# A change to a kernel

A Trainium2 kernel in Tile for eight cores. Each change is traced through the code before it is run; then its result is given, and at the end why.

## The inputs

From the reference program:

~~~python
D_MODEL = 1024
BATCH = 1
SEQ = 512
DEPTH = 2
GRID_W = 64
CTX_LEN = 256
HEAD_DIM = 64
ROPE_BASE = 10000.0
NORM_EPS = 1e-6
NEG_INF = -1e30
Q_BLOCK = 128
DIFF_HEADS = 4
DIFF_WIDTH = DIFF_HEADS * 2 * HEAD_DIM
NA_HEADS = 8
NA_WIDTH = NA_HEADS * HEAD_DIM
NA_MAX_ROWS = 8
NA_COLS = 16
AB_Q_COLS = DIFF_WIDTH + NA_WIDTH
AB_IN = 3 * DIFF_WIDTH + 3 * NA_WIDTH
AB_OUT = DIFF_WIDTH + NA_WIDTH
GQA_HEADS = 16
GQA_KV_HEADS = 4
GQA_GROUP = GQA_HEADS // GQA_KV_HEADS
SWA_WINDOW = 128
C_Q_COLS = GQA_HEADS * HEAD_DIM
C_KV_COLS = GQA_KV_HEADS * HEAD_DIM
C_IN = C_Q_COLS + 2 * C_KV_COLS
FFN_HIDDEN = (8 * D_MODEL + 3 * 256 - 1) // (3 * 256) * 256
N_EVEN = (DEPTH + 1) // 2
N_ODD = DEPTH // 2
kernel_name = "hybrid_diffattn_natten_swa_prefix_trunk"
_drawn_inputs = setup_float32
def setup_float32(seed: int = 0) -> dict:
    key = jax.random.key(0)
    ks = jax.random.split(key, 19)
    nrm = lambda k, shape, std: jax.random.normal(k, shape, jnp.float32) * std
    D = D_MODEL
    return {
        'x': nrm(ks[0], (BATCH, SEQ, D), 1.0),
        'c': nrm(ks[1], (BATCH, D), 1.0),
        'ctx': nrm(ks[2], (BATCH, CTX_LEN, D), 1.0),
        'c_ctx': nrm(ks[3], (D,), 1.0),
        'ada_w': nrm(ks[4], (DEPTH, D, 6 * D), 0.5 * D ** -0.5),
        'ada_b': nrm(ks[5], (DEPTH, 6 * D), 0.02),
        'norm_g': 1.0 + nrm(ks[6], (DEPTH, 2, D), 0.01),
        'w_in_ab': nrm(ks[7], (N_EVEN, D, AB_IN), D ** -0.5),
        'w_out_ab': nrm(ks[8], (N_EVEN, AB_OUT, D), AB_OUT ** -0.5),
        'diff_lambda': nrm(ks[9], (N_EVEN, 4, HEAD_DIM), 0.1),
        'diff_sub_g': 1.0 + nrm(ks[10], (N_EVEN, 2 * HEAD_DIM), 0.01),
        'na_rpb': nrm(ks[11], (N_EVEN, NA_HEADS, 2 * NA_MAX_ROWS - 1, 2 * NA_COLS - 1), 0.1),
        'w_in_c': nrm(ks[12], (N_ODD, D, C_IN), D ** -0.5),
        'w_out_c': nrm(ks[13], (N_ODD, C_Q_COLS, D), C_Q_COLS ** -0.5),
        'attn_sinks': nrm(ks[14], (N_ODD, GQA_HEADS), 0.5),
        'ffn_w1': nrm(ks[15], (DEPTH, D, FFN_HIDDEN), D ** -0.5),
        'ffn_w3': nrm(ks[16], (DEPTH, D, FFN_HIDDEN), D ** -0.5),
        'ffn_w2': nrm(ks[17], (DEPTH, FFN_HIDDEN, D), FFN_HIDDEN ** -0.5),
        'final_g': 1.0 + nrm(ks[18], (D,), 0.01),
    }
def setup_float32(seed=0):
    import zlib
    import numpy as np
    out = dict(_drawn_inputs(seed))
    spreads = {}
    factors = {'norm_g': 8.0,
     'diff_lambda': 8.0,
     'diff_sub_g': 21.95,
     'na_rpb': 8.0,
     'attn_sinks': 8.0,
     'final_g': 32.686}
    for name, (base, spread) in spreads.items():
        noise = np.random.default_rng([zlib.crc32(name.encode()), seed]).standard_normal(out[name].shape)
        drawn = base * np.exp(spread * noise) if base else spread * noise
        out[name] = jnp.asarray(drawn.astype(out[name].dtype))
    for name, factor in factors.items():
        out[name] = (out[name] * factor).astype(out[name].dtype)
    return out
def setup_inputs():
    return {k: jnp.asarray(v).astype(jnp.bfloat16) for k, v in setup_float32(0).items()}
~~~

## The kernel

This version passes the check below. Parts that the changes do not touch are left out, as marked.

~~~python
import math
import ml_dtypes
import numpy as np
import concourse.bass as bass
from concourse import mybir
from concourse.kernels.custom_comms.mesh import (
    tile_mesh_allgather_device,
    tile_mesh_alltoall_device,
)
AF = mybir.ActivationFunctionType
OP = mybir.AluOpType
AX = mybir.AxisListType
F32, F16, BF = mybir.dt.float32, mybir.dt.float16, mybir.dt.bfloat16
F32R = mybir.dt.float32r
CORES = ("core_a", "core_b", "hbm")
G = [list(range(8))]
EPS = 1e-6
NEG = -1e30
NX, NC_, NT = 512, 256, 768
LAM_INIT = 0.8 - 0.6 * math.exp(0.0)
HID = 352
KROWS = (128, 128, 96)
def input_shard_spec():
    return {
        "ada_w": (None, CORES, None),
        "c": (None, CORES),
        "c_ctx": (CORES,),
        "na_rpb": (None, CORES, None, None),
        "attn_sinks": (None, CORES),
        "ffn_w1": (None, None, CORES),
        "ffn_w3": (None, None, CORES),
    }
# ... lines 33 to 46 left out
def _na_mask():
    qc = np.arange(64)
    cs = np.clip(qc - 8, 0, 48)
    kc = np.arange(64)
    ok = (kc[None, :] >= cs[:, None]) & (kc[None, :] < cs[:, None] + 16)
    m = np.where(ok, 0.0, NEG).astype(np.float32)
    return np.concatenate([m, m], 0)
XR = {"x1_x": "xr0", "x2_0x": "xr1", "x3": "xr0", "x2_1x": "xr1"}
SHUF = [(i ^ 16) for i in range(32)]
def kernel(tc, ins, outs):
    nc = tc.nc
    V, S, P, T = nc.vector, nc.scalar, nc.gpsimd, nc.tensor
    dma = nc.sync.dma_start
    pid = nc.sync.partition_id()
# ... lines 61 to 74 left out
    ) as psB, tc.tile_pool(
        name="dr", bufs=1, space=bass.MemoryType.DRAM
    ) as dr, tc.manual_schedule():
        def big(name="S"):
            return psA.tile([128, 1024], F32, name=name, tag="S")
        def bank(name, shape, dt=F32):
            return psB.tile(shape, dt, name=name, tag="B")
        def run(gen):
            for _ in gen:
                pass
        def warm(n):
            ps = bank("warm", [128, 512])
            for _ in range(n):
                T.matmul(ps[:], lhsT=onesb, rhs=cbf[:, 0:512], start=True, stop=True)
        class Queue:
            def __init__(self):
                self.q = []
            def add(self, *gens):
                self.q.extend(gens)
            def step(self):
                while self.q:
                    try:
                        next(self.q[0])
                        return
                    except StopIteration:
                        self.q.pop(0)
            def drain(self):
                while self.q:
                    run(self.q.pop(0))
        bulk = []
        def after(inst, other):
            tc.add_manual_dep(
                inst.ins,
                other.ins.name,
                mybir.DependencyInfo(
                    mybir.DependencyClass.Sync, mybir.DependencyReason.DATA
                ),
                reason="paced load",
            )
        def ld(out, in_, gap=3, gate=None):
            d = dma(out=out, in_=in_)
            if gate is not None:
                after(d, gate)
            if len(bulk) >= gap:
                after(d, bulk[-gap])
            bulk.append(d)
        sdma = S.dma_start
        ccol = sb.tile([128, 2], BF, name="ccol")
        sdma(out=ccol[:, 0:1], in_=ins["c"].rearrange("a b -> b a"))
        sdma(out=ccol[:, 1:2], in_=ins["c_ctx"].rearrange("(a b) -> a b", b=1))
        cbf = sb.tile([128, 576], BF, name="cbf")
# ... lines 126 to 133 left out
        par1 = sb.tile([128, 128], BF, name="par1")
        par2 = sb.tile([9, 128], BF, name="par2")
        adaA = sb.tile([128, 2048], BF, name="adaA", tag="adaA")
        ld(adaA[:], ins["ada_w"][0, :, 0:2048])
        xtok = sb.tile([128, 6, 1024], BF, name="xtok", tag="A")
# ... lines 139 to 154 left out
        Wt = sb.tile([128, 8, 448], BF, name="Wt", tag="Wt")
        win = ins["w_in_ab"][0].rearrange("(t p) c -> p t c", p=128)
        for dst, off in ((0, 0), (64, 1024), (128, 512), (192, 2048), (384, 2560)):
# ... lines 158 to 163 left out
        rope = sb.tile([128, 1024], F32, name="rope")
        ld(rope[:], d_rope[:, :])
        cosT, sinT = rope[:, 0:512], rope[:, 512:1024]
        idh = sb.tile([128, 128], F16, name="idh")
        dma(out=idh[:], in_=d_h[:, :])
        rpb = dr.tile([64, 640], BF, name="rpb")
        zpad = sb.tile([64, 640], BF, name="zpad", tag="gsc")
# ... lines 171 to 177 left out
        lam = sb.tile([128, 256], BF, name="lam")
# ... lines 179 to 182 left out
        own = sb.tile([96, 1024], BF, name="own", tag="own")
# ... lines 184 to 186 left out
        TT = sb.tile([128, 14, 64], BF, name="TT")
# ... lines 188 to 197 left out
        adaB = sb.tile([128, 4096], BF, name="adaB", tag="adaBC")
        for i in range(2):
            ld(adaB[:, i * 2048 : i * 2048 + 2048], ins["ada_w"][0, :, 2048 + i * 2048 : 4096 + i * 2048])
        def load_wout(l, gate=None):
            w = sb.tile([128, 8, 1024], BF, name=f"wout{l}", tag="wout")
            src = ins["w_out_ab" if l == 0 else "w_out_c"][0].rearrange(
                "(t p) d -> p t d", p=128
            )
            for i in range(0, 8, 2):
                ld(w[:, i : i + 2], src[:, i : i + 2], 2, gate)
            return w
        def load_w13(l):
            w = sb.tile([128, 2, 8, HID], BF, name=f"w13_{l}", tag="w13")
            for k, nm in enumerate(("ffn_w1", "ffn_w3")):
                src = ins[nm][l].rearrange("(t p) d -> p t d", p=128)
                for i in range(0, 8, 4):
                    ld(w[:, k, i : i + 4], src[:, i : i + 4], 3)
            return w
        def load_w2(l, ts, gate=None):
            src = ins["ffn_w2"][l].rearrange("(r j) d -> j r d", r=8)
            for t in ts:
                w = sb.tile([128, 8, 1024], BF, name=f"w2_{l}_{t}", tag="ABC"[t])
                for i in range(0, 8, 2):
                    ld(
                        w[0 : KROWS[t], i : i + 2],
                        src[t * 128 : t * 128 + KROWS[t], i : i + 2],
                        2,
                        gate,
                    )
                w2[l][t] = w
        sink = sb.tile([1, 2], BF, name="sink")
# ... lines 229 to 232 left out
        eps = sb.tile([128, 1], F32, name="eps")
        V.memset(eps[:], EPS)
        th = sb.tile([128, 2], F32, name="th")
        S.activation(th[:], ccol[:], AF.Exp, scale=-1.0)
        sc = sb.tile([128, 2], F32, name="sc")
# ... lines 238 to 240 left out
        s4 = sb.tile([128, 4], F16, name="s4")
        V.tensor_copy(s4[:, 0:2], sc[:])
        V.tensor_tensor(s4[:, 2:4], sc[:], s4[:, 0:2], OP.subtract)
        def mods_send(w, nm, name):
            ps = bank("mod_ps", [128, 2, nm, 2])
            for m in range(nm):
                T.matmul(
                    ps[:, :, m, :],
                    lhsT=w[:, m * 128 : (m + 1) * 128],
                    rhs=s4[:].rearrange("p (h x) -> p h x", h=2),
                    start=True,
                    stop=True,
                )
                if m % 8 == 7:
                    yield
            part = sb.tile([128, 4 * nm], F32, name=f"modp_{name}", tag="modp")
            V.tensor_copy(part[:], ps[:].rearrange("p h m x -> p (h m x)"))
            allp = sb.tile([128, 8, 4 * nm], F32, name=f"moda_{name}", tag="moda")
            tile_mesh_allgather_device(
                tc, allp[:], part[:], "R p f -> S p R f", replica_groups=G, stream="m"
            )
            mod_parts[name] = allp
            yield
        def mods_recv(m0, nm, l, name):
            allp = mod_parts[name]
            out = sb.tile([128, nm, 2], F32, name=f"mod_{name}")
            b = PT1[:, l * 48 + m0 : l * 48 + m0 + nm]
            av = allp[:].rearrange("p r (h m x) -> p m x r h", h=2, x=2)
            for lo in range(0, nm, 16):
                sl = slice(lo, lo + 16)
                for x in range(2):
                    V.tensor_reduce(
                        out[:, sl, x], av[:, sl, x], axis=AX.XY, op=OP.add
                    )
                V.tensor_tensor(
                    out[:, sl],
                    out[:, sl],
                    b[:, sl].unsqueeze(2).to_broadcast([128, 16, 2]),
                    OP.add,
                )
                yield
            mod_out[name] = out
        mod_parts, mod_out = {}, {}
        def gscale(mod, m, l, n, name):
            g = sb.tile([128, 8, 2], F32, name=f"gs_{name}")
            V.scalar_tensor_tensor(
                g[:],
                mod[:, m : m + 8, :],
                1.0,
                PT1[:, 96 + (l * 2 + n) * 8 : 104 + (l * 2 + n) * 8]
                .unsqueeze(2)
                .to_broadcast([128, 8, 2]),
                OP.add,
                OP.mult,
            )
            return g
        I32 = mybir.dt.int32
        def rsqrt(out, ps, n, mul, tg):
            v = wk.tile([128, n], F32, name="rv", tag="rv" + tg, bufs=1)
# ... lines 300 to 306 left out
            t = wk.tile([128, n], F32, name="rn", tag="rn" + tg, bufs=1)
# ... lines 308 to 314 left out
        def rsqrt_act(out, ps, n, mul, tg):
            v = wk.tile([128, n], F32, name="rv", tag="rv" + tg, bufs=1)
            S.activation(v[:], ps, AF.Ln, scale=mul, bias=eps[:])
            S.activation(out, v[:], AF.Exp, scale=-0.5)
            yield
        xT = sb.tile([128, 8, NT], BF, name="xT", tag="C")
        junk = sb.tile([128, 1024], BF, name="junk", tag="qk")
        junk2 = sb.tile([128, 1024], BF, name="junk2", tag="m1")
        ssc = sb.tile([128, 6], F32, name="ssc")
        PT1 = sb.tile([128, 128], F32, name="PT1")
        PT2 = sb.tile([128, 9], F32, name="PT2")
        onesr_ = sb.tile([128, 128], F32, name="onesr_")
        for i, t in enumerate((4, 5, 0, 1, 2, 3)):
# ... lines 328 to 352 left out
            if i == 3:
# ... lines 354 to 356 left out
                shA = sb.tile([128, 8, 2], F16, name="shA")
                V.tensor_copy(shA[:], modA[:, 0:8, :])
        def xTk(k, lo, hi):
            return xT[:, k, lo:hi]
        Wmt = sb.tile([128, 2, 8, 448], F16, name="Wmt", tag="B")
# ... lines 362 to 365 left out
        rC = sb.tile([128, 6], F32, name="rC")
# ... lines 367 to 385 left out
        qk = sb.tile([128, NT], F32, name="qk", tag="qk")
        m1 = sb.tile([128, NT], F32, name="m1", tag="m1")
        m2 = sb.tile([128, NT], F32, name="m2")
        qb = sb.tile([128, 2, 2], F32, name="qb")
        def qk_proj(i, xc):
            lo, hi = ((0, 512), (512, 768))[xc]
            ps = bank("qkp", [128, hi - lo])
            for k in range(8):
                T.matmul(
                    ps[:],
                    lhsT=Wm[xc][:, k, i * 128 : (i + 1) * 128],
                    rhs=xTk(k, lo, hi),
                    start=k == 0,
                    stop=k == 7,
                )
            return ps, lo, hi
        def qk_evac(mm, ps, lo, hi):
            V.tensor_tensor(mm[:, lo:hi], ps[:], rB[:, lo:hi], OP.mult)
        warm(4)
        p_dx = qk_proj(0, 0)
        run(rg)
        dg = sb.tile([128, 6, 128], F32, name="dg", tag="m1")
# ... lines 408 to 424 left out
        rB = sb.tile([128, NT], F32, name="rB")
        S.copy(rB[:], ssb[:, 0:NT])
        qbp = bank("qbp", [128, 2, 2])
        for i in range(2):
            for k in range(8):
# ... lines 430 to 437 left out
        qbr = sb.tile([128, 2], F32, name="qbr")
        V.stream_shuffle(qbr[:], qb[:, 0, :], SHUF)
        qk_evac(m1, *p_dx)
        Aq = sb.tile([128, NT], F16, name="Aq", tag="Aq")
        Bk = sb.tile([128, NT], F16, name="Bk", tag="Bk")
        Ck = sb.tile([128, NT], F16, name="Ck")
        def split(lo, hi):
            S.copy(Bk[64:128, lo:hi], qk[64:128, lo:hi])
            S.copy(Aq[0:64, lo:hi], qk[0:64, lo:hi])
            V.tensor_tensor(
                Ck[64:128, lo:hi], qk[64:128, lo:hi], Bk[64:128, lo:hi], OP.subtract
            )
            V.tensor_copy(Bk[0:64, lo:hi], Bk[64:128, lo:hi])
            V.tensor_copy(Ck[0:64, lo:hi], Ck[64:128, lo:hi])
            V.tensor_tensor(
                Aq[64:128, lo:hi], qk[0:64, lo:hi], Aq[0:64, lo:hi], OP.subtract
            )
        qn = sb.tile([128, NT], F16, name="qn", tag="qn")
        kn = sb.tile([128, NT], F16, name="kn", tag="kn")
        P.memset(qn[64:128, :], 0.0)
        P.memset(kn[64:128, :], 0.0)
        osc = sb.tile([128, 8, 64], F16, name="osc")
        P.memset(osc[64:128, :, 32:64], 0.0)
        TB = TT
        P.tensor_tensor(
            TB[:], TT[:], namask.unsqueeze(1).to_broadcast([128, 14, 64]), OP.add
        )
        def na_qk(xc, lo, hi):
            for o, r0 in ((qn, 0), (kn, 64)):
                S.activation(
                    o[0:64, lo:hi],
                    m2[r0 : r0 + 64, lo:hi],
                    AF.Identity,
                    bias=qb[r0 : r0 + 64, 1, xc : xc + 1],
                )
        shf = sb.tile([128, 512], F32, name="shf", tag="xr0")
        V.stream_shuffle(shf[:], m1[:, 0:512], SHUF)
        t1 = sb.tile([128, 512], F32, name="t1", tag="xr1")
        V.scalar_tensor_tensor(t1[:], m1[:, 0:512], qb[:, 0, 0:1], cosT, OP.add, OP.mult)
        V.scalar_tensor_tensor(shf[:], shf[:], qbr[:, 0:1], sinT, OP.add, OP.mult)
        V.tensor_tensor(qk[:, 0:512], t1[:], shf[:], OP.add)
        p_dc = qk_proj(0, 1)
        vb = sb.tile([128, 2, 192], F32, name="vb")
        vbp = bank("vbp", [128, 2, 192])
        for xc in range(2):
            for k in range(8):
# ... lines 484 to 489 left out
                )
        S.copy(vb[:], vbp[:])
        Vt = sb.tile([128, 6, 192], F16, name="Vt")
        def v_proj(t):
            xc = 1 if t >= 4 else 0
            ps = bank("vps", [128, 192])
            for k in range(8):
                T.matmul(
                    ps[:],
                    lhsT=xTk(k, t * 128, (t + 1) * 128),
                    rhs=Wm[xc][:, k, 256:448],
                    start=k == 0,
                    stop=k == 7,
                )
            vt = wk.tile([128, 192], F32, name="vt", tag="vt")
            S.activation(vt[:], ps[:], AF.Copy, scale=rC[:, t : t + 1])
            P.tensor_tensor(Vt[:, t, :], vt[:], vb[:, xc, :], OP.add)
        qk_evac(m1, *p_dc)
        for t in range(3):
            v_proj(t)
        split(0, 512)
        S.activation(qk[:, 512:768], m1[:, 512:768], AF.Identity, bias=qb[:, 0, 1:2])
        split(512, 768)
        for t in range(3, 6):
            v_proj(t)
        def na_proj():
            p_nx = qk_proj(1, 0)
            yield
            qk_evac(m2, *p_nx)
            p_nc = qk_proj(1, 1)
            yield
            qk_evac(m2, *p_nc)
            na_qk(0, 0, 512)
            yield
            na_qk(1, 512, 768)
            yield
        bg = Queue()
        def attention(tiles, heat=0):
            n = len(tiles)
            st = [None] * n
            def scores(i):
                st[i] = {"s": tiles[i][0]()}
            def first(i):
                parts, s, d = tiles[i][1], st[i]["s"], st[i]
                d["nm"] = wk.tile([128, 2], F32, name="nm", tag="nm", bufs=4)
                d["l"] = wk.tile([128, 2], F32, name="l", tag="l", bufs=4)
                d["p"] = wk.tile([128, 768], F16, name="p", tag="p", bufs=3)
                if len(parts) == 1:
                    lo, hi = parts[0]
                    V.tensor_reduce(
                        d["nm"][:, 0:1], s[:, lo:hi], axis=AX.X, op=OP.max, negate=True
                    )
                else:
                    lo, hi = parts[0][0], parts[-1][1]
                    V.tensor_reduce(
                        d["nm"][:],
                        s[:, lo:hi].rearrange("p (a b) -> p a b", a=2),
                        axis=AX.X,
                        op=OP.max,
                        negate=True,
                    )
                o = 0
                for z, (lo, hi) in enumerate(parts):
                    S.activation(
                        d["p"][:, o : o + hi - lo],
                        s[:, lo:hi],
                        AF.Exp,
                        bias=d["nm"][:, z : z + 1],
                        accum_out=d["l"][:, z : z + 1],
                    )
                    o += hi - lo
            def second(i):
                parts, nkt, d = tiles[i][1], tiles[i][2], st[i]
                m = len(parts)
                r = wk.tile([128, 2], F32, name="r", tag="r", bufs=4)
                V.reciprocal(r[:, 0:m], d["l"][:, 0:m])
                w = nkt * 128 // m
                p = d["p"]
                for z in range(m):
                    sl = slice(z * w, (z + 1) * w)
                    V.tensor_scalar_mul(p[:, sl], p[:, sl], r[:, z : z + 1])
                ps = bank("pT", [128, nkt, 128], F16)
                for k in range(nkt):
                    T.transpose(ps[:, k, :], p[:, k * 128 : (k + 1) * 128], idh[:])
                d["pt"] = wk.tile([128, 6, 128], F16, name="pt", tag="pt", bufs=3)
                S.copy(d["pt"][:, 0:nkt, :], ps[:])
            scores(0)
            fin = [None] * n
            for i in range(n + 3):
                if 0 <= i - 3 < n and fin[i - 3]:
                    fin[i - 3]()
                if i + 1 < n:
                    scores(i + 1)
                if i < n:
                    first(i)
                bg.step()
                if heat and i < n:
                    warm(heat)
                if 0 <= i - 2 < n:
                    fin[i - 2] = tiles[i - 2][3](st[i - 2]["pt"])
                bg.step()
                if 0 <= i - 1 < n:
                    second(i - 1)
                bg.step()
        def a2a(src, shape, dt, name, stream, tag=None):
            dst = sb.tile(shape, dt, name=name, tag=tag or name)
            tile_mesh_alltoall_device(tc, dst[:], src[:], replica_groups=G, stream=stream)
            return dst
        def score(out, prods):
            for z, (l, r) in enumerate(prods):
                T.matmul(out, lhsT=l, rhs=r, start=z == 0, stop=z == len(prods) - 1)
        def pause(n):
            for _ in range(n):
                yield
        recv = {}
        def c_tile(j):
            q = slice(512 + j * 128, 640 + j * 128)
            def scores():
                s = big()
                score(s[:, 0:256], ((Aq[:, q], Bk[:, 512:768]), (Aq[:, q], Ck[:, 512:768])))
                score(s[:, 256:512], ((qn[:, q], kn[:, 512:768]),))
                return s
            def values(pt):
                ops = bank("ops", [128, 2, 128])
                for z, (c0, c1) in enumerate(((0, 128), (128, 192))):
                    M = c1 - c0
                    for y in range(2):
                        T.matmul(
                            ops[0:M, z, :],
                            lhsT=Vt[:, 4 + y, c0:c1],
                            rhs=pt[:, 2 * z + y, :],
                            start=y == 0,
                            stop=y == 1,
                        )
                def fin():
                    for z, M in enumerate((128, 64)):
                        V.tensor_copy(
                            osc[0:M, 4 * j : 4 * j + 4, 32 * z : 32 * z + 32],
                            ops[0:M, z, :].rearrange("p (a b) -> p a b", a=4),
                        )
                    if j == 1:
                        rc = a2a(osc, [128, 8, 64], F16, "orc", "c")
                        recv["Dc"], recv["Nc"] = rc[:, :, 0:32], rc[0:64, :, 32:64]
                return fin
            return scores, ((0, 256), (256, 512)), 4, values
        def x_tile(kind, j):
            M = 128 if kind == "D" else 64
            q = slice(j * 128, j * 128 + 128)
            def scores():
                s = big()
                for lo, hi in ((0, 512), (512, 768)):
                    if kind == "D":
                        pr = ((Aq[:, q], Bk[:, lo:hi]), (Aq[:, q], Ck[:, lo:hi]))
                    else:
                        pr = ((qn[:, q], kn[:, lo:hi]),)
                        if lo == 0:
                            pr += ((identb, TB[:, 6 - 2 * j : 14 - 2 * j, :]),)
                    score(s[:, lo:hi], pr)
                return s
            def values(pt):
                if j == 0:
                    osend[kind] = sb.tile([M, 8, 64], F16, name=f"os{kind}x", tag=f"os{kind}x")
                ops = bank("ops", [M, 128])
                for kt in range(6):
                    T.matmul(
                        ops[:],
                        lhsT=Vt[:, kt, 0:128] if kind == "D" else Vt[:, kt, 128:192],
                        rhs=pt[:, kt, :],
                        start=kt == 0,
                        stop=kt == 5,
                    )
                def fin():
                    V.tensor_copy(
                        osend[kind][:, 2 * j : 2 * j + 2, :],
                        ops[:].rearrange("p (a b) -> p a b", a=2),
                    )
                    if j == 3:
                        recv[kind + "x"] = a2a(
                            osend[kind], [M, 8, 64], F16, f"or{kind}x", "x"
                        )[:]
                        if kind == "D":
                            bg.add(pause(4), owner0_a("x"))
                return fin
            return scores, ((0, 768),), 6, values
        osend = {}
        def bc(ap, n):
            return ap.unsqueeze(2).to_broadcast([128, 8, n])
        def setup_own():
            pt2 = bank("pt2", [128, 12], BF)
            T.transpose(pt2[:, 0:9], par2[:], identb[0:9, 0:9])
            S.copy(PT2[:], pt2[:, 0:9])
            for nm, lo, n in (("x", 0, 64), ("c", 64, 32)):
                r = sb.tile([128, 8, n], F32, name=f"res_{nm}")
                ps = bank("ops", [128, 8, n], BF)
                for k in range(8):
                    T.transpose(
                        ps[:, k, :],
                        own[lo : lo + n, k * 128 : (k + 1) * 128],
                        identb[lo : lo + n, lo : lo + n],
                    )
                S.copy(r[:], ps[:])
                xres[nm] = r
                yield
            lsum = sb.tile([128, 2], F32, name="lsum")
            lprod = sb.tile([128, 2, 64], F32, name="lprod")
            lv = lam[:].rearrange("p (a b d) -> p a b d", a=2, b=2)
            V.tensor_tensor(lprod[:], lv[:, :, 0, :], lv[:, :, 1, :], OP.mult)
            V.tensor_reduce(lsum[:], lprod[:], axis=AX.X, op=OP.add)
            lexp = sb.tile([128, 2], F32, name="lexp")
            S.activation(lexp[:], lsum[:], AF.Exp)
            yield
            V.scalar_tensor_tensor(
                nlam[:], lexp[:, 1:2], -LAM_INIT, lexp[:, 0:1], OP.add, OP.subtract
            )
            V.tensor_scalar_mul(subg[:], PT2[:, 8:9], 1.0 - LAM_INIT)
            yield
        xres = {}
        nlam = sb.tile([128, 1], F32, name="nlam")
        subg = sb.tile([128, 1], F32, name="subg")
        def rms_rstd(s2, n, out):
            ps = bank("ssn", [128, n])
            for k in range(8):
                T.matmul(ps[:], lhsT=onesb, rhs=s2[:, k, :], start=k == 0, stop=k == 7)
            yield
            yield from rsqrt_act(out, ps[:], n, 1.0 / 1024, str(n))
        def gather(outs_, ins_, stream):
            with tc.collective(
# ... lines 717 to 729 left out
        def norm_mod_gather(src, s2, gs, sh, n, name, ch, res):
            r = wk.tile([128, n], F32, name="rs", tag="rs" + str(n))
            t = wk.tile([128, 8, n], F32, name="nt", tag="nt" + str(n), bufs=1)
            P.tensor_tensor(t[:], src[:], bc(gs, n), OP.mult)
            yield from rms_rstd(s2, n, r[:])
            w = 4 if ch == "x" else 8
            parts = [slice(k, k + w) for k in range(0, 8, w)]
            halls, hh = [], []
            for sl in parts:
                V.tensor_tensor(
                    t[:, sl], t[:, sl], r[:].unsqueeze(1).to_broadcast([128, w, n]), OP.mult
                )
            yield
            for z, sl in enumerate(parts):
                h = sb.tile([128, w, n], F16, name=f"h_{name}{z}", tag=f"h{ch}{z}")
                V.tensor_tensor(h[:], t[:, sl], sh[:, sl].unsqueeze(2).to_broadcast([128, w, n]), OP.add)
                hall = sb.tile(
                    [128, 8, w * n],
                    F16,
                    name=f"ha_{name}{z}",
                    tag=f"hax{z}" if ch == "x" else "Wt",
                )
                hh.append(h[:].rearrange("p k n -> p (k n)"))
                halls.append(hall)
            gather(halls, hh, ch)
            def view(k):
                a = halls[k // w][:].rearrange("p r (k n) -> p r k n", k=w)
                return a[:, :, k % w, :]
            res.append(view)
            yield
        def project_residual(steps, n, res, gate, name, out):
            o = sb.tile([128, 8, n], F32, name=name, tag=XR.get(name, name))
            s2 = wk.tile([128, 8, n], BF, name="s2", tag="s2" + str(n), bufs=1)
            out.extend((o, s2))
            pss = [bank("prj", [128, 4, n]) for _ in range(2)]
            one = len(steps) == 1
            for g, grp in enumerate(steps):
                last = g == len(steps) - 1
                for h in range(2):
                    ps = pss[h]
                    sl = slice(4 * h, 4 * h + 4)
                    for d in range(4):
                        for z, (w, mv) in enumerate(grp):
                            T.matmul(
                                ps[:, d, :],
                                lhsT=w[:, (4 * h + d) * 128 : (4 * h + d + 1) * 128],
                                rhs=mv,
                                start=g == 0 and z == 0 and (d == 0 or one),
                                stop=last and z == len(grp) - 1 and (d == 3 or one),
                            )
                        if d == 1:
                            yield
                    if not last:
                        continue
                    V.tensor_tensor(
                        o[:, sl],
                        ps[:],
                        gate[:, sl].unsqueeze(2).to_broadcast([128, 4, n]),
                        OP.mult,
                    )
                    V.tensor_tensor(o[:, sl], o[:, sl], res[:, sl], OP.add)
                    S.activation(s2[:, sl], o[:, sl], AF.Square)
                    yield
        oTs, x1s, hs = {}, {}, {"c": [], "x": []}
        def owner0_a(ch):
            n = 64 if ch == "x" else 32
            rd = recv["D" + ch]
            yield
            a = sb.tile([128, 4, n], F32, name=f"a_{ch}")
            dv = rd.rearrange("p (h s) n -> p h s n", s=2)
            V.scalar_tensor_tensor(
                a[:], dv[:, :, 1, :], nlam[:], dv[:, :, 0, :], OP.mult, OP.add
            )
            a2 = wk.tile([128, 4, n], BF, name="a2", tag="a2" + ch, bufs=1)
            V.tensor_tensor(a2[:], a[:], a[:], OP.mult)
            yield
            ps = bank("ssa", [128, 4 * n])
            T.matmul(
                ps[:],
                lhsT=onesb,
                rhs=a2[:].rearrange("p h n -> p (h n)"),
                start=True,
                stop=True,
            )
            yield
            r = wk.tile([128, 4 * n], F32, name="ra", tag="ra" + ch, bufs=1)
            yield from rsqrt_act(r[:], ps[:], 4 * n, 1.0 / 128, "a" + ch)
            oT = sb.tile([128, 8, n], F16, name=f"oT_{ch}")
            V.scalar_tensor_tensor(
                oT[:, 0:4, :],
                a[:],
                subg[:],
                r[:].rearrange("p (h n) -> p h n", h=4),
                OP.mult,
                OP.mult,
            )
            oTs[ch] = oT
            yield
        def owner0_b(ch):
            n = 64 if ch == "x" else 32
            xc = 0 if ch == "x" else 1
            oT, modB = oTs[ch], mod_out["B"]
            nv = recv["N" + ch].rearrange("p (t s) n -> p t s n", s=2)
            S.copy(oT[0:64, 4:8, :], nv[:, :, 0, :])
            V.tensor_copy(oT[64:128, 4:8, :], nv[:, :, 1, :])
            yield
            out = []
            yield from project_residual(
                [[(wout[0][:, k, :], oT[:, k, :]) for k in range(8)]],
                n,
                xres[ch],
                modB[:, 0:8, xc],
                f"x1_{ch}",
                out,
            )
            x1s[ch] = out[0]
            yield
            yield from norm_mod_gather(
                *out, gsB[0][:, :, xc], modB[:, 8:16, xc], n, f"f0{ch}", ch, hs[ch]
            )
        gsB = []
        def mods_b():
            yield from mods_recv(16, 32, 0, "B")
            gsB.append(gscale(mod_out["B"], 16, 0, 1, "B"))
            yield
        Wc = sb.tile([128, 8, 256], BF, name="Wc", tag="adaA")
        wcin = ins["w_in_c"][0].rearrange("(t p) c -> p t c", p=128)
        ld(Wc[:, :, 0:128], wcin[:, :, bass.ds(pid * 128, 128)], 3)
        for dst, off in ((128, 1024), (192, 1280)):
            ld(
                Wc[:, :, dst : dst + 64],
                wcin[:, :, bass.ds((pid // 2) * 64 + off, 64)],
                3,
            )
        ada1 = sb.tile([128, 6144], BF, name="ada1", tag="adaBC")
        for i in range(3):
            sl = slice(i * 2048, i * 2048 + 2048)
            ld(ada1[:, sl], ins["ada_w"][1, :, sl], 2)
        load_w2(0, (0, 2, 1))
        bg.add(na_proj(), mods_send(adaB, 32, "B"), setup_own(), mods_b())
        attention(
            [x_tile("D", j) for j in range(4)]
            + [x_tile("N", j) for j in range(4)]
            + [c_tile(0), c_tile(1)]
        )
        bg.drain()
        def ffn13(l, hall, ch, name, out, parts=((0, 1, 2),)):
            n = 64 if ch == "x" else 32
            gs, where = [], {}
            for i, part in enumerate(parts):
                g = sb.tile(
                    [128, 8, len(part), n],
                    BF,
                    name=f"gs_{name}{i}",
                    tag=("qk" if i == 0 else "osNx") if ch == "x" else "gsc",
                )
                gs.append(g)
                for z, t in enumerate(part):
                    where[t] = g[:, :, z, :]
            V.memset(where[2][96:128], 0.0)
            N = 8 * n
            for t in range(3):
                M = KROWS[t]
                pa = bank("fa", [128, 512])[0:M, 0:N]
                pb = big("fb")[0:M, 0:N]
                tt = wk.tile([128, 512], F32, name="tt", tag="tt", bufs=1)[0:M, 0:N]
                u = wk.tile([128, 512], F32, name="u", tag="u", bufs=1)[0:M, 0:N]
                order = [(0, 0), (0, 4), (1, 0), (1, 4)]
                if t == 0:
                    order = [(0, 0), (1, 0), (0, 4), (1, 4)]
                for w, k0 in order:
                    for k in range(k0, k0 + 4):
                        T.matmul(
                            (pa, pb)[w],
                            lhsT=w13[l][:, w, k, t * 128 : t * 128 + M],
                            rhs=hall(k),
# ... lines 906 to 908 left out
                    if (w, k0) == (0, 4):
                        S.activation(tt, pa, AF.Exp, scale=-1.0)
                        V.tensor_scalar(tt, tt, 1.0, 1e18, OP.add, OP.min)
                        S.activation(tt, tt, AF.Ln)
                        S.activation(tt, tt, AF.Exp, scale=-1.0)
# ... lines 914 to 916 left out
                V.tensor_tensor(
                    where[t][0:M],
                    u.rearrange("p (s n) -> p s n", s=8),
                    pb.rearrange("p (s n) -> p s n", s=8),
                    OP.mult,
                )
                for i, part in enumerate(parts):
                    if part[-1] == t:
                        k = len(part) * n
                        grecv = sb.tile(
                            [128, 8, k],
                            BF,
                            name=f"gr_{name}{i}",
                            tag=("m1" if i == 0 else "orNx") if ch == "x" else "grc",
                        )
                        tile_mesh_alltoall_device(
# ... lines 933 to 935 left out
                            replica_groups=G,
                            stream=ch,
                        )
                        gr = grecv[:].rearrange("p s (t n) -> p s t n", n=n)
                        out.append([(t2, gr[:, :, z, :]) for z, t2 in enumerate(part)])
                yield
        def w2_steps(l, groups):
            return [
                [
                    (w2[l][t][0 : KROWS[t], r, :], g[0 : KROWS[t], r, :])
                    for t, g in grp
                    for r in range(8)
                ]
                for grp in groups
            ]
        modB = mod_out["B"]
        grc, grx, oc, ox, h1c, h1x = [], [], [], [], [], []
        ob, ca = owner0_b("x"), owner0_a("c")
        warm(3)
        for i, _ in enumerate(ob):
            if i == 5:
                next(ca)
                next(ca)
        run(ca)
        warm(4)
        cb = owner0_b("c")
        for _ in range(5):
            next(cb)
        wout[1] = load_wout(1)
        for i, _ in enumerate(ffn13(0, hs["x"][0], "x", "0x", grx)):
            if i >= 1:
                next(cb, None)
        run(cb)
        run(mods_send(ada1, 48, "C"))
        run(ffn13(0, hs["c"][0], "c", "0c", grc))
        run(mods_recv(0, 48, 1, "C"))
        mod1 = mod_out["C"]
        gs1 = gscale(mod1, 8, 1, 0, "1")
        gs2 = gscale(mod1, 32, 1, 1, "2")
        w13[1] = load_w13(1)
        run(
            project_residual(
                w2_steps(0, grx), 64, x1s["x"], modB[:, 24:32, 0], "x2_0x", ox
            )
        )
        x2x = ox[0]
        run(norm_mod_gather(*ox, gs1[:, :, 0], mod1[:, 0:8, 0], 64, "a1x", "x", h1x))
        run(
            project_residual(
                w2_steps(0, grc), 32, x1s["c"], modB[:, 24:32, 1], "x2_0c", oc
            )
        )
        nc1 = norm_mod_gather(*oc, gs1[:, :, 1], mod1[:, 0:8, 1], 32, "a1c", "c", h1c)
        next(nc1)
        warm(4)
        run(nc1)
        h1c, h1x = h1c[0], h1x[0]
        kk = sb.tile([128, NT], F16, name="kk", tag="Aq")
        v1 = sb.tile([128, 6, 64], F16, name="v1", tag="kn")
        q1 = sb.tile([128, 512], F16, name="q1", tag="qn")
        vT = sb.tile([128, NT], F16, name="vT", tag="Bk")
        def proj(dst, hall, c0, c1, k0=0, k1=8):
            for k in range(k0, k1):
                T.matmul(
                    dst,
                    lhsT=Wc[:, k, c0:c1],
                    rhs=hall(k),
                    start=k == 0,
                    stop=k == 7,
                )
        def vtrans(t0, t1):
            ps = bank("v1p", [128, t1 - t0, 64], F16)
            for t in range(t0, t1):
                T.transpose(
                    ps[:, t - t0, :],
                    vT[64:128, t * 128 : (t + 1) * 128],
                    idh[64:128, 64:128],
                )
            S.copy(v1[:, t0:t1, :], ps[:])
        psk = bank("kx", [128, 512])
        psq = bank("qx", [128, 512])
        proj(psk[:], h1x, 128, 256, 0, 4)
        proj(psq[:], h1x, 0, 128, 0, 4)
        proj(psk[:], h1x, 128, 256, 4, 8)
        proj(psq[:], h1x, 0, 128, 4, 8)
        mk = wk.tile([128, 512], F32, name="rmk", tag="tt", bufs=1)[0:64]
        shk = wk.tile([128, 512], F32, name="rsk", tag="nt64", bufs=1)[0:64]
        mq = wk.tile([128, 512], F32, name="rmq", tag="rt64", bufs=1)
        shq = wk.tile([128, 512], F32, name="rsq", tag="u", bufs=1)
        S.copy(mk, psk[0:64, :])
        S.activation(mq[:], psq[:], AF.Copy, scale=0.125)
        S.copy(vT[64:128, 0:512], psk[64:128, :])
        V.stream_shuffle(shk, mk, SHUF)
        P.tensor_tensor(mk, mk, cosT[0:64], OP.mult)
        V.tensor_tensor(shk, shk, sinT[0:64], OP.mult)
        hv = (slice(0, 256), slice(256, 512))
        for sl in hv:
            V.stream_shuffle(shq[:, sl], mq[:, sl], SHUF)
            P.tensor_tensor(mq[:, sl], mq[:, sl], cosT[:, sl], OP.mult)
            V.tensor_tensor(shq[:, sl], shq[:, sl], sinT[:, sl], OP.mult)
        V.tensor_tensor(kk[0:64, 0:512], mk, shk, OP.add)
        for sl in hv:
            V.tensor_tensor(q1[:, sl], mq[:, sl], shq[:, sl], OP.add)
        ps = bank("kc", [128, 256])
        proj(ps[:], h1c, 128, 256)
        S.copy(kk[0:64, 512:768], ps[0:64, :])
        S.copy(kk[64:128, 512:768], ps[0:64, :])
        S.copy(vT[64:128, 512:768], ps[64:128, :])
        vtrans(0, 4)
        vtrans(4, 6)
        S.copy(kk[64:128, 0:512], kk[0:64, 0:512])
        warm(3)
        onesr = onesb[0:1, :]
        o1 = sb.tile([128, 8, 64], F16, name="o1", tag="osDx")
        def s_tile(j, a):
            ks = [k for k in (j - 1, j, j + 1) if 0 <= k < 4]
            lo = 512 - 128 * len(ks)
            nkt = len(ks) + 2
            pr = slice(64 * a, 64 * a + 64)
            def scores():
                s = big("s1")
                q = q1[pr, j * 128 : (j + 1) * 128]
                mm = T.matmul(
                    s[:, lo:512],
                    lhsT=q,
                    rhs=kk[pr, ks[0] * 128 : (ks[-1] + 1) * 128],
                    start=True,
                    stop=False,
                )
                gate1.append(mm)
                ms = [(i, mskL if k < j else mskU) for i, k in enumerate(ks) if k != j]
                for z, (i, mk) in enumerate(ms):
                    T.matmul(
                        s[:, lo + i * 128 : lo + (i + 1) * 128],
                        lhsT=identb,
                        rhs=mk,
                        start=False,
                        stop=z == len(ms) - 1,
                    )
                T.matmul(
                    s[:, 512:768], lhsT=q, rhs=kk[pr, 512:768], start=True, stop=True
                )
                T.matmul(
                    s[:, 768:769],
                    lhsT=onesr,
                    rhs=sink[0:1, a : a + 1],
                    start=True,
                    stop=True,
                )
                return s
            def values(pt):
                if a == 0:
                    ops1.append(bank("ops1", [128, 128]))
                ops = ops1[-1]
                for z, kt in enumerate(ks + [4, 5]):
                    T.matmul(
                        ops[pr, :],
                        lhsT=v1[:, kt, :],
                        rhs=pt[:, z, :],
                        start=z == 0,
                        stop=z == nkt - 1,
                    )
                if a == 1:
                    return lambda: V.tensor_copy(
                        o1[:, 2 * j : 2 * j + 2, :],
                        ops[:].rearrange("p (a b) -> p a b", a=2),
                    )
            return scores, ((lo, 769),), nkt, values
        ops1, gate1 = [], []
        def load_late():
            yield
            load_w2(1, (0, 1, 2), gate1[0])
            yield
        bg.add(load_late())
        attention([s_tile(j, a) for j in range(4) for a in range(2)], 1)
        bg.drain()
        r1 = a2a(o1, [128, 8, 64], F16, "r1", "x", "orDx")
        o3, h3, gr1, o4 = [], [], [], []
        warm(4)
        run(
            project_residual(
                [[(wout[1][:, k, :], r1[:, k, :]) for k in range(8)]],
                64,
                x2x,
                mod1[:, 16:24, 0],
                "x3",
                o3,
            )
        )
        run(norm_mod_gather(*o3, gs2[:, :, 0], mod1[:, 24:32, 0], 64, "f1x", "x", h3))
        warm(13)
        run(ffn13(1, h3[0], "x", "1x", gr1, ((0, 1), (2,))))
        run(
            project_residual(
                w2_steps(1, gr1), 64, o3[0], mod1[:, 40:48, 0], "x2_1x", o4
            )
        )
        x4, s2 = o4
        r = wk.tile([128, 64], F32, name="rs", tag="rs64")
        t = wk.tile([128, 8, 64], F32, name="nt", tag="nt64", bufs=1)
        P.tensor_tensor(t[:], x4[:], bc(PT2[:, 0:8], 64), OP.mult)
        run(rms_rstd(s2, 64, r[:]))
        y = sb.tile([128, 8, 64], BF, name="y")
        yts, yalls = [], []
        out2 = outs[0][0].rearrange("(r p) d -> p r d", p=64)
        for h in range(2):
            sl = slice(4 * h, 4 * h + 4)
            V.tensor_tensor(
                y[:, sl],
# ... lines 1145 to 1151 left out
            yt = sb.tile([64, 512], BF, name=f"yt{h}", tag=("own", "osDx")[h])
            V.tensor_copy(yt[:], yp[:].rearrange("p k d -> p (k d)"))
            yts.append(yt[:])
            yalls.append(
                sb.tile([64, 8, 512], BF, name=f"yall{h}", tag=("wout", "w13")[h])
# ... lines 1157 to 1161 left out
~~~

## The check

Each version is built for the chip and then run in the instruction-level simulator with its race detector on. The run must end, and the outputs must be finite and agree with the reference within bounds. A version can fail by a data race, a semaphore race, a deadlock, NaN or inf, wrong values, a read of memory that it has not written, or a refusal by the build. The simulator fills memory that was never written with NaN and refuses most reads of bytes that still belong to an earlier tile. Tile gives a tile its slot at its first write; tiles of one tag take their slots in the order in which the code first writes them, while other ready work may be reordered; a deadlock over slots is found when the kernel is built.

## Change 1, to the kernel above

~~~diff
--- before.py
+++ after.py
@@ -513,17 +513,16 @@
         for t in range(3, 6):
             v_proj(t)
         def na_proj():
+            p_nc = qk_proj(1, 1)
+            qk_evac(m2, *p_nc)
+            na_qk(1, 512, 768)
             p_nx = qk_proj(1, 0)
             yield
             qk_evac(m2, *p_nx)
-            p_nc = qk_proj(1, 1)
-            yield
-            qk_evac(m2, *p_nc)
+            yield
             na_qk(0, 0, 512)
             yield
-            na_qk(1, 512, 768)
-            yield
-        bg = Queue()
+        bg, bg2 = Queue(), Queue()
         def attention(tiles, heat=0):
             n = len(tiles)
             st = [None] * n
@@ -584,10 +583,11 @@
                     first(i)
                 bg.step()
                 if heat and i < n:
-                    warm(heat)
+                    warm(heat + (2 if i < 2 else 0))
                 if 0 <= i - 2 < n:
                     fin[i - 2] = tiles[i - 2][3](st[i - 2]["pt"])
                 bg.step()
+                bg2.step()
                 if 0 <= i - 1 < n:
                     second(i - 1)
                 bg.step()
@@ -630,6 +630,7 @@
                     if j == 1:
                         rc = a2a(osc, [128, 8, 64], F16, "orc", "c")
                         recv["Dc"], recv["Nc"] = rc[:, :, 0:32], rc[0:64, :, 32:64]
+                        bg.add(pause(4), owner0_c())
                 return fin
             return scores, ((0, 256), (256, 512)), 4, values
         def x_tile(kind, j):
@@ -668,7 +669,7 @@
                             osend[kind], [M, 8, 64], F16, f"or{kind}x", "x"
                         )[:]
                         if kind == "D":
-                            bg.add(pause(4), owner0_a("x"))
+                            bg2.add(pause(2), owner0_a("x"))
                 return fin
             return scores, ((0, 768),), 6, values
         osend = {}
@@ -852,27 +853,6 @@
             yield from mods_recv(16, 32, 0, "B")
             gsB.append(gscale(mod_out["B"], 16, 0, 1, "B"))
             yield
-        Wc = sb.tile([128, 8, 256], BF, name="Wc", tag="adaA")
-        wcin = ins["w_in_c"][0].rearrange("(t p) c -> p t c", p=128)
-        ld(Wc[:, :, 0:128], wcin[:, :, bass.ds(pid * 128, 128)], 3)
-        for dst, off in ((128, 1024), (192, 1280)):
-            ld(
-                Wc[:, :, dst : dst + 64],
-                wcin[:, :, bass.ds((pid // 2) * 64 + off, 64)],
-                3,
-            )
-        ada1 = sb.tile([128, 6144], BF, name="ada1", tag="adaBC")
-        for i in range(3):
-            sl = slice(i * 2048, i * 2048 + 2048)
-            ld(ada1[:, sl], ins["ada_w"][1, :, sl], 2)
-        load_w2(0, (0, 2, 1))
-        bg.add(na_proj(), mods_send(adaB, 32, "B"), setup_own(), mods_b())
-        attention(
-            [x_tile("D", j) for j in range(4)]
-            + [x_tile("N", j) for j in range(4)]
-            + [c_tile(0), c_tile(1)]
-        )
-        bg.drain()
         def ffn13(l, hall, ch, name, out, parts=((0, 1, 2),)):
             n = 64 if ch == "x" else 32
             gs, where = [], {}
@@ -891,7 +871,7 @@
             for t in range(3):
                 M = KROWS[t]
                 pa = bank("fa", [128, 512])[0:M, 0:N]
-                pb = big("fb")[0:M, 0:N]
+                pb = (big("fb") if ch == "x" else bank("fb", [128, 512]))[0:M, 0:N]
                 tt = wk.tile([128, 512], F32, name="tt", tag="tt", bufs=1)[0:M, 0:N]
                 u = wk.tile([128, 512], F32, name="u", tag="u", bufs=1)[0:M, 0:N]
                 order = [(0, 0), (0, 4), (1, 0), (1, 4)]
@@ -939,6 +919,33 @@
                         gr = grecv[:].rearrange("p s (t n) -> p s t n", n=n)
                         out.append([(t2, gr[:, :, z, :]) for z, t2 in enumerate(part)])
                 yield
+        grc, grx = [], []
+        def owner0_c():
+            yield from owner0_a("c")
+            yield from owner0_b("c")
+            yield from pause(5)
+            yield from ffn13(0, hs["c"][0], "c", "0c", grc)
+        Wc = sb.tile([128, 8, 256], BF, name="Wc", tag="adaA")
+        wcin = ins["w_in_c"][0].rearrange("(t p) c -> p t c", p=128)
+        ld(Wc[:, :, 0:128], wcin[:, :, bass.ds(pid * 128, 128)], 3)
+        for dst, off in ((128, 1024), (192, 1280)):
+            ld(
+                Wc[:, :, dst : dst + 64],
+                wcin[:, :, bass.ds((pid // 2) * 64 + off, 64)],
+                3,
+            )
+        ada1 = sb.tile([128, 6144], BF, name="ada1", tag="adaBC")
+        for i in range(3):
+            sl = slice(i * 2048, i * 2048 + 2048)
+            ld(ada1[:, sl], ins["ada_w"][1, :, sl], 2)
+        load_w2(0, (0, 2, 1))
+        bg.add(na_proj(), mods_send(adaB, 32, "B"), setup_own(), mods_b())
+        attention(
+            [x_tile("D", 0), x_tile("D", 1), c_tile(0), c_tile(1)]
+            + [x_tile("D", 2), x_tile("D", 3)]
+            + [x_tile("N", j) for j in range(4)]
+        )
+        bg2.drain()
         def w2_steps(l, groups):
             return [
                 [
@@ -949,46 +956,41 @@
                 for grp in groups
             ]
         modB = mod_out["B"]
-        grc, grx, oc, ox, h1c, h1x = [], [], [], [], [], []
-        ob, ca = owner0_b("x"), owner0_a("c")
-        warm(3)
-        for i, _ in enumerate(ob):
-            if i == 5:
-                next(ca)
-                next(ca)
-        run(ca)
-        warm(4)
-        cb = owner0_b("c")
+        oc, ox, h1c, h1x = [], [], [], []
+        def mods_c():
+            yield from mods_send(ada1, 48, "C")
+            yield from pause(4)
+            yield from mods_recv(0, 48, 1, "C")
+        bg.add(mods_c())
         for _ in range(5):
-            next(cb)
+            bg.step()
+        for i, _ in enumerate(owner0_b("x")):
+            if i >= 5:
+                bg.step()
+                bg.step()
+        for _ in range(8):
+            bg.step()
         wout[1] = load_wout(1)
         for i, _ in enumerate(ffn13(0, hs["x"][0], "x", "0x", grx)):
-            if i >= 1:
-                next(cb, None)
-        run(cb)
-        run(mods_send(ada1, 48, "C"))
-        run(ffn13(0, hs["c"][0], "c", "0c", grc))
-        run(mods_recv(0, 48, 1, "C"))
+            bg.step()
+        bg.drain()
         mod1 = mod_out["C"]
         gs1 = gscale(mod1, 8, 1, 0, "1")
         gs2 = gscale(mod1, 32, 1, 1, "2")
         w13[1] = load_w13(1)
         run(
             project_residual(
-                w2_steps(0, grx), 64, x1s["x"], modB[:, 24:32, 0], "x2_0x", ox
+                w2_steps(0, grc), 32, x1s["c"], modB[:, 24:32, 1], "x2_0c", oc
             )
         )
+        nc1 = norm_mod_gather(*oc, gs1[:, :, 1], mod1[:, 0:8, 1], 32, "a1c", "c", h1c)
+        for _ in project_residual(
+            w2_steps(0, grx), 64, x1s["x"], modB[:, 24:32, 0], "x2_0x", ox
+        ):
+            next(nc1, None)
+        run(nc1)
         x2x = ox[0]
         run(norm_mod_gather(*ox, gs1[:, :, 0], mod1[:, 0:8, 0], 64, "a1x", "x", h1x))
-        run(
-            project_residual(
-                w2_steps(0, grc), 32, x1s["c"], modB[:, 24:32, 1], "x2_0c", oc
-            )
-        )
-        nc1 = norm_mod_gather(*oc, gs1[:, :, 1], mod1[:, 0:8, 1], 32, "a1c", "c", h1c)
-        next(nc1)
-        warm(4)
-        run(nc1)
         h1c, h1x = h1c[0], h1x[0]
         kk = sb.tile([128, NT], F16, name="kk", tag="Aq")
         v1 = sb.tile([128, 6, 64], F16, name="v1", tag="kn")
@@ -1012,6 +1014,13 @@
                     idh[64:128, 64:128],
                 )
             S.copy(v1[:, t0:t1, :], ps[:])
+        ps = bank("kc", [128, 256])
+        proj(ps[:], h1c, 128, 256)
+        S.copy(kk[0:64, 512:768], ps[0:64, :])
+        S.copy(kk[64:128, 512:768], ps[0:64, :])
+        S.copy(vT[64:128, 512:768], ps[64:128, :])
+        vtrans(4, 6)
+        warm(12)
         psk = bank("kx", [128, 512])
         psq = bank("qx", [128, 512])
         proj(psk[:], h1x, 128, 256, 0, 4)
@@ -1036,15 +1045,10 @@
         V.tensor_tensor(kk[0:64, 0:512], mk, shk, OP.add)
         for sl in hv:
             V.tensor_tensor(q1[:, sl], mq[:, sl], shq[:, sl], OP.add)
-        ps = bank("kc", [128, 256])
-        proj(ps[:], h1c, 128, 256)
-        S.copy(kk[0:64, 512:768], ps[0:64, :])
-        S.copy(kk[64:128, 512:768], ps[0:64, :])
-        S.copy(vT[64:128, 512:768], ps[64:128, :])
+        warm(2)
         vtrans(0, 4)
-        vtrans(4, 6)
         S.copy(kk[64:128, 0:512], kk[0:64, 0:512])
-        warm(3)
+        warm(4)
         onesr = onesb[0:1, :]
         o1 = sb.tile([128, 8, 64], F16, name="o1", tag="osDx")
         def s_tile(j, a):
~~~

### Trace

**Step 1. Hunks in order.**
- `na_proj`: the context half (`qk_proj(1, 1)`, `qk_evac`, `na_qk(1, 512, 768)`) moves before the first yield. It touches `m2`, `qn`, `kn` and PSUM tag "B". `bg2` is a second queue.
- `attention`: `warm(heat + 2)` for i < 2 when `heat` is set, and one `bg2.step()` per trip.
- `c_tile.fin`: adds `pause(4), owner0_c()` to `bg`.
- `x_tile.fin`: `owner0_a("x")` moves to `bg2` after `pause(2)`.
- The loads and the `attention` call move below `ffn13`; tile order is D0, D1, c0, c1, D2, D3, N0..N3.
- `ffn13`: for "c", `pb` is a `bank` (tag "B") instead of a `big` (tag "S").
- `owner0_c` chains owner a, owner b, `pause(5)` and `ffn13` for the context.
- After attention: `mods_c` goes on `bg`, with counted steps around `owner0_b("x")` and `ffn13`.
- Layer 0 down-projections: context first, its norm interleaved with the x projection.
- Layer 1: the `kc` projection and `vtrans(4, 6)` come before `psk`/`psq`, and the warm counts change.

**Step 2. Are `qn`/`kn` written before c0 reads them?** c0 is tile 2; `scores(2)` is called at i = 1 and reads `qn[:, 512:640]` and `kn[:, 512:768]`. At i = 0 the first `bg.step()` runs `na_proj` to its first yield, which includes `na_qk(1, 512, 768)`. That reads `m2[:, 512:768]`, written two lines earlier by `qk_evac(m2, *p_nc)`. Rows 64..127 come from the two `P.memset` calls. Steps two and three at i = 0 do the x evacuation and `na_qk(0, 0, 512)`, long before `scores(6)` at i = 5. No unwritten column is read.

**Step 3. The background count up to i = 4.** `mods_send(adaB, 32)` yields at m = 7, 15, 23, 31 and once at the end: 5. `setup_own` yields 4 times. `mods_b` yields 2 + 1. With 3 for `na_proj` the total is 15, which is 3 steps times i = 0..4. So `nlam`, `subg`, `xres`, `mod_out["B"]` and `gsB` exist when i = 5 begins.

**Step 4. Can `owner0_c` start too early?** c1 is tile 3: `values` runs at i = 5 and its `fin` at the head of i = 6. c0's `fin` ran at i = 5, so both halves of `osc[:, 0:8]` are filled and the a2a sends complete data. `fin` then sets `recv["Dc"]` and `recv["Nc"]` before `bg.add`. From i = 6 to 12 there are 21 steps: 4 pauses, 5 for `owner0_a`, 10 for `owner0_b` (1 + 4 + 1 + 4), and 2 of `pause(5)`. `owner0_b` reads `mod_out["B"]` from i = 9, five trips after it was set. The name `owner0_c` is bound above the attention call.

**Step 5. And `owner0_a("x")`?** D3 is tile 5: `values` at i = 7, `fin` at i = 8. `bg2` steps at i = 8 and 9 are pauses; i = 10..12 take three yields of `owner0_a`. `bg2.drain()` then runs the rest through `oTs[ch] = oT`. N3 is tile 9, whose `fin` at i = 12 sets `recv["Nx"]`. Both exist before `owner0_b("x")`.

**Step 6. PSUM slots of tag "B" during attention.** The pool's buffer count is in left-out lines. Tiles get a slot at first write, so `pss[1]` holds none until h = 1. At i = 9: `ops` of tile 7 is held until its `fin`, the second `bg.step()` opens `pss[0]` (d = 0, 1), then `second(8)` takes and empties `pT`, and the third step closes `pss[0]`. That is three live. At i = 10 step one opens `pss[1]`, `values(8)` takes `ops`, and step two closes `pss[1]` before `pT`. At i = 11, `ssn` is written in one step and read by the Ln in the next, beside `ops`. At i = 12, `ssa` for x is written after `ops(9)` has been evacuated by `values`' sequel at the head of that trip only for tile 9; no further `ops` is taken. The unchanged `mods_send` bank beside `ops` and `pT` already needs three, so no trip asks for more than the earlier code's three.

**Step 7. `ffn13` for the context with two "B" banks.** After attention, five steps run pauses 3..5, then begin t = 0. `pa` and `pb` are both read inside the trip; the printed yield stands after the multiply (906 to 908 and 914 to 916 are left out). Shape `[0:M, 0:256]` fp32 fits one 2 KiB bank; the Trainium skill limits a matmul output to one bank.

**Step 8. Counted steps to `mods_c`.** `owner0_b("x")` yields 10 times, i = 5..9 gives 10 steps. The eight following steps take up `mods_c`. `bg.drain()` guarantees `mod_out["C"]` before `mod1`. `grc` is filled too, since t = 2 appended it.

**Step 9. Does any reused tag wait on a later access?** Program order is fixed by `manual_schedule`, so a slot wait is dangerous only where the old tile is touched after the new one's first write.
- "wout": `load_wout(1)` follows both `owner0_b` generators.
- "w13": `load_w13(1)` follows `bg.drain()` and the x loop.
- "Wt": `ha_f0c` is written at i = 12, and `ha_a1c` only after the context `ffn13` read it.
- "moda"/"modp": B is consumed at i = 4, C sent later.
- "adaBC", "B" and "C": the loads are emitted ahead of `mods_send(adaB)` and `na_proj`, whose readers sit on TensorE and need no data from those loads.
- "tt" and "u" are used within a single trip of `ffn13`.

None crosses.

**Step 10. Do the x and context chains share scratch?** `rs`, `nt`, `s2` and `rv` carry the width 64 or 32; `a2`, `ra` and `rv` in owner a carry the channel. `oT_x` and `oT_c` are separate. Interleaving overwrites nothing.

**Step 11. Collectives.** Stream "c" keeps its order: `orc`, `f0c`, the context a2a, `a1c`. Each wait for received data comes after that collective's send in the same program on every core, so moving them among x sends builds no cycle in the printed lines. The body of `gather` is left out.

**Step 12. Down-projections.** `oc` is filled by `run` before `norm_mod_gather(*oc, ...)` unpacks it. The x projection has one group, so four yields; `nc1` has four, the last after `res.append(view)`. `ssn` and `pss` are distinct tiles in distinct banks, so `start` in one cannot clear the other. The Trainium skill makes the cleared zone one bank.

**Step 13. Layer 1 head.** `kc` reads `h1c`, unpacked above. It writes `kk[:, 512:768]` and `vT[64:128, 512:768]`, then `vtrans(4, 6)` reads exactly those columns. `vtrans(0, 4)` still follows `S.copy(vT[64:128, 0:512], ...)`. All of `v1` and `kk` is written before `s_tile`. Tags "Aq", "kn" and "Bk" had their last readers in attention. The `warm` tiles are write-only.

**Step 14. Weighing.** No new SBUF tile appears, and every moved read has its writer earlier in code. The riskiest access is `owner0_c` reading `mod_out["B"]` inside attention; the count of 15 steps by i = 4 and `if j == 1` at i = 6 close it. What remains is the unseen pool size and collective body. The forecast is that the version passes.

Verdict before the run: it passes the check (chance of passing: 86 in 100).

### Result

The version passed the check.

## Why change 1 passed

A near version read memory that it had not written, or went out of bounds:

~~~text
concourse.bass_interp.WorkerFailure: Worker process crashed during simulation: 1 (exit code 1), 2 (exit code 1), 3 (exit code 1), 4 (exit code 1), 5 (exit code 1), 6 (exit code 1), 7 (exit code 1), 8 (exit code 1)
Worker 1 raised RuntimeError: Attempt to read data for sbuf tensor qn_407 (id: 53) accessed memory that's partially uninitialized
(The other workers' errors are in this exception's `raised`, and on stderr.)
~~~

From that version to this one:

~~~diff
--- before.py
+++ after.py
@@ -942,6 +942,6 @@
         bg.add(na_proj(), mods_send(adaB, 32, "B"), setup_own(), mods_b())
         attention(
-            [x_tile("D", 0), c_tile(0), c_tile(1)]
-            + [x_tile("D", j) for j in range(1, 4)]
+            [x_tile("D", 0), x_tile("D", 1), c_tile(0), c_tile(1)]
+            + [x_tile("D", 2), x_tile("D", 3)]
             + [x_tile("N", j) for j in range(4)]
         )
~~~

The narrowest place is the first c tile's read of `qn[:, q]` and `kn[:, 512:768]`. Rows 64 to 127 come from the two `P.memset` calls; rows 0 to 63 come only from `na_qk`, which runs inside the background generator `na_proj`. `attention` issues `scores(i + 1)` before the first `bg.step()` of trip i.

In the passing list, `[x_tile("D", 0), x_tile("D", 1), c_tile(0), c_tile(1)]`, c0 is tile 2, so its scores are issued at i = 1. The first `bg.step()` of i = 0 has by then run `na_proj` to its first yield, which now includes `na_qk(1, 512, 768)`. The moved context half and the second D tile are both needed.

The near version had `[x_tile("D", 0), c_tile(0), c_tile(1)]`. There c0 is tile 1, and its scores are issued at i = 0 before any `bg.step()`. Only the memset half of `qn` held data, which fits "sbuf tensor qn_407 ... partially uninitialized". The message names no reading instruction; in the printed code only the c and N score matmuls read `qn`, and c0's is the only one issued before `na_qk(1, 512, 768)`.

The rule comes from the code's issue order and the checker's refusal of unwritten bytes. In the kernel before the change, c tiles were 8 and 9, and the scores of tile 8 came at i = 7, after the whole of `na_proj`.

On a chip. No chip run of this version is shown, and a pass in the simulator leaves that open.

The trace in hindsight. The forecast was right. Step 2 decided it: scores(2) at i = 1, after the first background step of i = 0. Recounting gives the same 15 steps, 21 steps and yields of 5, 10 and 4. Step 2 has one slip that changes nothing: `qk_evac(m2, *p_nc)` stands one line before `na_qk(1, 512, 768)`, not two.

Step 9 is false in "None crosses." By its own test, `adaB` is touched after `ada1`, of the same tag "adaBC", is first written in the code; `xT`, tag "C", is likewise read by `na_proj` after `load_w2(0, (0, 2, 1))`. Its "Program order is fixed by `manual_schedule`" is a guess.

Step 14 names `mod_out["B"]` as riskiest; that has five trips of margin, `qn` one.

Steps 6, 7 and 11 rest on the unseen pool size, `ffn13` lines and `gather`. The pass settles the doubts over slots at the build, and the rest for the simulator only.

To carry over. When tiles are reordered in a pipelined loop whose operands are produced by a background queue, find the trip in which each moved tile's scores are issued, one ahead of its own, and count the background steps already run before that line.
